# A change to a kernel

A Trainium2 kernel in raw Bass. Each change is traced through the code before it is run; then its result is given, and at the end why.

## The inputs

From the reference program:

~~~python
D_MODEL = 1024
BATCH = 1
SEQ = 512
DEPTH = 1
DEC_BATCH = 8
DEC_SEQ = 1
PAST_LEN = 2048
PAGE_SIZE = 128
M_HEADS = 4
M_HEAD_DIM = 128
M_WIDTH = M_HEADS * M_HEAD_DIM
M_CONV = 4
M_CHUNK = 64
A_HEADS = 8
A_KV_HEADS = 2
A_HEAD_DIM = 64
A_WIDTH = A_HEADS * A_HEAD_DIM
A_GROUP = A_HEADS // A_KV_HEADS
A_SCALE = A_HEAD_DIM ** -0.5
CMP_STRIDE = 16
CMP_BLOCK = 2 * CMP_STRIDE
CMP_HIDDEN = A_HEAD_DIM
SEL_BLOCK = 64
N_SEL = 16
WINDOW = 512
Q_BLOCK = 128
R_HEADS = 8
R_HEAD_DIM = 64
R_WIDTH = R_HEADS * R_HEAD_DIM
R_DECAY_RANK = 64
R_A_RANK = 64
R_GATE_RANK = 128
R_COLS = 3 * R_WIDTH + R_DECAY_RANK + R_A_RANK + R_GATE_RANK
LN_X_EPS = 64e-5
D_FF = ((-(-8 * D_MODEL // 3)) + 255) // 256 * 256
IN_SPLITS = (2 * M_WIDTH, M_WIDTH, M_WIDTH, 2 * M_HEADS,
             A_WIDTH, 6 * A_KV_HEADS * A_HEAD_DIM, 3 * A_HEADS,
             R_COLS, 3 * D_MODEL)
IN_COLS = sum(IN_SPLITS)
RMS_EPS = 1e-6
NEG = -1e30
FORCE = 1e9
~~~

The reference program's inputs, by name, type and shape:

~~~text
x_prompt: float32 [1, 512, 1024]
x_sample: float32 [8, 1, 1024]
cache_cmp_k: float32 [1, 160, 128, 2, 64]
cache_cmp_v: float32 [1, 160, 128, 2, 64]
cache_slc_k: float32 [1, 160, 128, 2, 64]
cache_slc_v: float32 [1, 160, 128, 2, 64]
cache_win_k: float32 [1, 8, 512, 2, 64]
cache_win_v: float32 [1, 8, 512, 2, 64]
state_mlstm_conv: float32 [1, 8, 3, 1024]
state_mlstm_C: float32 [1, 8, 4, 128, 128]
state_mlstm_n: float32 [1, 8, 4, 128]
state_mlstm_m: float32 [1, 8, 4]
state_rwkv_shift: float32 [1, 8, 1, 1792]
state_rwkv: float32 [1, 8, 8, 64, 64]
page_table: int32 [8, 16]
norm1_g: float32 [1, 1024]
w_in: float32 [1, 1024, 8224]
mlstm_if_bias: float32 [1, 2, 4]
mlstm_conv_w: float32 [1, 4, 1024]
mlstm_conv_b: float32 [1, 1024]
nsa_cmp_pe: float32 [1, 2, 32, 64]
nsa_cmp_w1: float32 [1, 2, 2048, 64]
nsa_cmp_w2: float32 [1, 2, 64, 64]
rwkv_mu: float32 [1, 1792]
rwkv_w0: float32 [1, 512]
rwkv_w2: float32 [1, 64, 512]
rwkv_a0: float32 [1, 512]
rwkv_a2: float32 [1, 64, 512]
rwkv_g2: float32 [1, 128, 512]
rwkv_k_k: float32 [1, 512]
rwkv_k_a: float32 [1, 512]
rwkv_r_k: float32 [1, 8, 64]
rwkv_ln_g: float32 [1, 512]
rwkv_ln_b: float32 [1, 512]
w_branch_m: float32 [1, 512, 1024]
w_branch_a: float32 [1, 512, 1024]
w_branch_r: float32 [1, 512, 1024]
w_out: float32 [1, 1024, 1024]
norm2_g: float32 [1, 1024]
w_gate_up: float32 [1, 1024, 5632]
w_down: float32 [1, 2816, 1024]
final_norm_g: float32 [1024]
~~~

## The kernel

This version passes the check below. Parts that the changes do not touch are left out, as marked.

~~~python
from contextlib import ExitStack
import concourse.bass as bass
from concourse import mybir
import numpy as np
F32 = mybir.dt.float32
I32 = mybir.dt.int32
ALU = mybir.AluOpType
ACT = mybir.ActivationFunctionType
AX = mybir.AxisListType
D, T, NS = 1024, 512, 8
TOK = T + NS
HALF = TOK // 2
KT = D // 128
MH, MD = 4, 128
NPAGE, PAGE = 16, 128
NBLK = 33
FF = 2816
FT = FF // 128
RMS_EPS, LN_EPS = 1e-6, 64e-5
NEG = -1e30
RING = 4
CH = 64
NC_ = T // CH
SCALE = 64 ** -0.5
KSCALE = MD ** -0.5
N_RWKV, N_MQK, N_MV, N_MO, N_Q, N_KV = 14, 8, 4, 4, 4, 6
# ... lines 27 to 56 left out
    at, cols, out = 0, {}, []
# ... lines 58 to 62 left out
def block_selector():
    e = np.zeros((128, NPAGE, 2, 64))
    for b in range(32):
        e[b, b // 2, b % 2] = 1.0
    return e.reshape(128, 2048)[0:32].astype(np.float32)
PRM = {}
# ... lines 69 to 73 left out
NPRM = _at
class Counts:
    def __init__(self, nc, ctx, known):
        self.nc, self.ctx, self.known, self.found, self.sems, self.count = nc, ctx, known, {}, {}, {}
    def sem(self, key):
        if key not in self.sems:
            self.sems[key] = self.ctx.enter_context(self.nc.semaphore(key))
        return self.sems[key]
    def _add(self, key, name, n):
        self.count[key] = self.count.get(key, 0) + n
        if name:
            self.found[name] = (key, self.count[key])
        return self.sem(key), n
    def step(self, engine, *name):
        return self._add(engine + "_steps", name, 1)
    def tile_done(self, g):
        return self._add("tile_done", ("tile", g), 1)
    def moved(self, name, *index, lane=""):
        return self._add(f"moved_{name}{lane}", (name, *index), 16)
    def so_far(self, engine):
        return self.sem(engine + "_steps"), self.count[engine + "_steps"]
    def at(self, *name):
        key, value = self.known[name] if self.known else ("pe_steps", 1)
        return self.sem(key), value
def v3(ap, a):
    return ap.rearrange("p (a n) -> p a n", a=a)
def build(nc, io, known, phases):
    ctx = ExitStack()
    with ctx:
        counts = Counts(nc, ctx, known)
        sem, step, tile_done, moved, so_far, at = (counts.sem, counts.step, counts.tile_done, counts.moved,
                                                   counts.so_far, counts.at)
        _, CC = constants()
        NCN = max(b for _, b in CC.values())
        def sb(name, n, dt=F32):
            return ctx.enter_context(nc.sbuf_tensor(name, [128, n], dt))
        PS = ctx.enter_context(nc.psum_tensor("PS", [128, 8, 512], F32))
# ... lines 111 to 117 left out
        def C(name, a=None):
            v = cn[:, CC[name][0]:CC[name][1]]
            return v if a is None else v3(v, a)
        def col(name, i=0):
            a = PRM[name][0] + i
            return prm[:, a:a + 1]
        def region(at, n):
            return arena[:, at:at + n]
        def tiles(ap, n):
            return v3(ap, n)
        def halves(ap):
            return v3(ap, 2)
        def pair(i):
            return PS[:, 2 * i:2 * i + 2, 0:HALF]
        XN = tiles(xn[:, :], KT)
        YR = tiles(yr[:, :], 4)
        id128 = C("ident")
        PIECES = []
        start = {}
        def plan(name, sizes):
            start[name] = len(PIECES)
            PIECES.extend(sizes)
# ... lines 140 to 147 left out
        def weight(g, k):
            s = g % RING
            return ring[:, s * 1024 + k * 128:s * 1024 + (k + 1) * 128]
        def product(pe, g, bank, src, first=True, last=True, kts=8, k0=0):
            pe.wait_ge(*at("weights", g))
            for k in range(kts):
                for half in range(2):
                    ins = nc.tensor.matmul(PS[:, 2 * bank + half, 0:HALF], weight(g, k),
                                           src[:, k0 + k, half * HALF:(half + 1) * HALF],
                                           start=first and k == 0, stop=last and k == kts - 1)
            ins.then_inc(*tile_done(g))
        def meet(eng, name, phase):
            if name + "_steps" in counts.count:
                eng.wait_ge(*so_far(name))
            eng.sem_inc(sem("phase_left"), 1)
            eng.wait_ge(sem("phase_left"), 4 * (phase + 1))
        def bones(pe, src, names, which="bones"):
            for t in range(4):
                for half in range(2):
                    ins = nc.tensor.matmul(PS[:, 2 * t + half, 0:HALF], C(which), src[:, t, half * HALF:(half + 1) * HALF],
                                           start=True, stop=True)
            ins.then_inc(*step("pe", *names))
        ALL8 = PS[:, :, 0:HALF]
        def all8(ap):
            return ap.rearrange("p (t n) -> p t n", t=8)
        X0 = tiles(region(0, KT * TOK), KT)
        SQ = tiles(region(KT * TOK, KT * TOK), KT)
        def norm_pe(pe, tag, sq):
            pe.wait_ge(*at(tag, "squares"))
            for k in range(KT):
                for half in range(2):
                    ins = nc.tensor.matmul(PS[:, 6 + half, 0:HALF], C("ones"), sq[:, k, half * HALF:(half + 1) * HALF],
                                           start=k == 0, stop=k == KT - 1)
            ins.then_inc(*step("pe", tag, "sum"))
        def norm_act(act, tag):
            act.wait_ge(*at(tag, "mean"))
            nc.scalar.activation(rs[:, :], rs[:, :], ACT.Sqrt).then_inc(*step("act", tag, "root"))
            act.wait_ge(*so_far("act"))
        def norm_dve(v, tag, src, sq, dst, gain):
            nc.vector.tensor_tensor(sq, src, src, ALU.mult).then_inc(*step("dve", tag, "squares"))
            v.wait_ge(*so_far("dve"))
            v.wait_ge(*at(tag, "sum"))
            nc.vector.tensor_scalar(halves(rs[:, :]), pair(3), 1.0 / D, RMS_EPS, ALU.mult, ALU.add).then_inc(*step("dve", tag, "mean"))
            v.wait_ge(*so_far("dve"))
            v.wait_ge(*at(tag, "root"))
            nc.vector.reciprocal(rs[:, :], rs[:, :]).then_inc(*step("dve"))
            v.wait_ge(*so_far("dve"))
            for k in range(KT):
                nc.vector.scalar_tensor_tensor(dst[:, k, :], src[:, k, :], col(gain, k), rs[:, :], ALU.mult, ALU.mult).then_inc(*step("dve", tag, "out"))
            v.wait_ge(*so_far("dve"))
        class Norm1:
            def pe(pe):
                pe.wait_ge(*at("cn"))
                norm_pe(pe, "norm1", SQ)
            def act(act):
                norm_act(act, "norm1")
            def dve(v):
                v.wait_ge(*at("x"))
                v.wait_ge(*at("cn"))
                v.wait_ge(*at("prm"))
                norm_dve(v, "norm1", X0, SQ, XN, "g1")
            def pool(p):
                p.dma_start(cn[:, :], io["cn"]).then_inc(*moved("cn"))
                p.dma_start(prm[:, :], io["prm"]).then_inc(*moved("prm"))
                p.dma_start(region(0, KT * TOK), io["x"]).then_inc(*moved("x"))
        a = 0
        def take(n):
            nonlocal a
            a += n
            return region(a - n, n)
# ... lines 218 to 224 left out
        MX = tiles(mixed, 14)
        RC = tiles(raw, 14)
        shift = small_r[:, 0:112].rearrange("p (t b) -> p t b", t=14)
        WS = small_r[:, 112:144].rearrange("p (t b) -> p t b", t=4)
        GL = small_r[:, 144:176].rearrange("p (t c) -> p t c", t=4)
        R_, K_, V_ = MX[:, 0:4, :], MX[:, 4:8, :], MX[:, 8:12, :]
        LW, AA, KK, TMP, G, BN = (tiles(r, 4) for r in (LWr, AAr, KKr, TMPr, Gr, BNr))
# ... lines 232 to 234 left out
        AR = raw[:, 0:4096].rearrange("p (t c k n) -> p t c k n", t=4, c=NC_, k=2)
        BH = tiles(raw[:, 4096:6144], 4)
        KH, CUM = tiles(KHr, 4), tiles(CUMr, 4)
        CUMc = CUMr.rearrange("p (t c n) -> p t c n", t=4, c=NC_)
        ROW = {n: rows[:, i * 2048:(i + 1) * 2048].rearrange("p (c t n) -> p c t n", c=NC_, t=4) for i, n in enumerate("vbk")}
        big = region(14 * TOK + 14 * (TOK + 1), 8192)
        MB = big[:, 0:4096].rearrange("p (c t k n) -> p c t k n", c=NC_, t=4, k=2)
        MK = big[:, 4096:8192].rearrange("p (c t k n) -> p c t k n", c=NC_, t=4, k=2)
        MTt, Tt, TTt = (mixed[:, i * 2048:(i + 1) * 2048].rearrange("p (g n) -> p g n", g=32) for i in range(3))
        Wt = CUMr.rearrange("p (g n) -> p g n", g=32)
        OFF = MB[:, :, :, 0, :].rearrange("p c t n -> p (c t) n")
        Ssr, SAr, SBr = rows[:, 0:2048], rows[:, 2048:4096], rows[:, 4096:6144]
        XU = small_r
        def sview(ap):
            return ap.rearrange("p (b t n) -> p b t n", b=NS, t=4)
        def per_bt(ap):
            return ap.rearrange("p t b -> p b t").unsqueeze(3).broadcast_to([128, NS, 4, 64])
        ST = [sb(f"rwkv_state{i}", 256) for i in range(2)]
        XS, US = sb("rwkv_x", 256), sb("rwkv_u", 256)
        def q4(ap):
            return v3(ap, 4)
        BANKS4 = [PS[:, 0:4, :], PS[:, 4:8, :]]
        def b4(ap):
            return v3(ap, 4)
        def sc(x, t):
            return x[:, :, T:TOK]
        class Rwkv:
            def pe(pe):
# ... lines 263 to 348 left out
                for c in range(NC_):
                    pe.wait_ge(*at("st", c))
                    S = q4(ST[c % 2][:, :])
# ... lines 352 to 366 left out
                    U = q4(US[:, :])
# ... lines 368 to 376 left out
                    for t in range(4):
                        for h in range(2):
# ... lines 379 to 381 left out
                            nc.tensor.matmul(PS[q, 2, n], U[q, t, :], MB[q, c, t, 1, :], start=False, stop=False)
                            ins = nc.tensor.matmul(PS[q, 2, n], ROW["v"][q, c, t, :], MK[q, c, t, 1, :], start=False, stop=True)
                    ins.then_inc(*step("pe", "y_ps", c))
                pe.wait_ge(*at("y_sb", NC_ - 1))
# ... lines 386 to 542 left out
                def wide(name):
                    return C(name).unsqueeze(1).broadcast_to([128, 32, 64])
# ... lines 545 to 590 left out
            def pool(p):
                nc.gpsimd.memset(RC[:, :, 0:1], 0.0).then_inc(*step("pool", "zero_col"))
                p.dma_start(small_r[:, 0:112], io["rwkv_shift"]).then_inc(*moved("shift"))
                p.dma_start(rows[:, 0:1024], io["lora"]).then_inc(*moved("lora"))
                p.wait_ge(*at("raw", 13))
                p.dma_start(io["o_shift"].rearrange("p (t b) -> p t b", t=14), RC[:, :, T:TOK + 1]).then_inc(*moved("shift_out"))
                p.wait_ge(*at("lora_ps", 11))
                p.dma_start(Ssr, io["rwkv_state"]).then_inc(*moved("s_rwkv"))
                p.wait_ge(*at("s_state"))
                p.dma_start(io["o_sS"], Ssr).then_inc(*moved("s_state_out"))
                p.wait_ge(*at("st", NC_))
                p.dma_start(io["o_pS"], ST[NC_ % 2][:, :]).then_inc(*moved("p_state_out"))
                for n in ("shift_out", "s_state_out", "p_state_out"):
                    p.wait_ge(*at(n))
        TOP = 37900
        ym, ya, g24 = region(TOP - 2080, 2080), region(TOP - 4160, 2080), region(TOP - 4680, TOK)
        YM, YA = tiles(ym, 4), tiles(ya, 4)
        a = 0
        qkraw = take(8 * (T + 3))
        QKR = tiles(qkraw, 8)
        SFULL = take(8 * NS * 4).rearrange("p (t b j) -> p t b j", t=8, b=NS)
# ... lines 612 to 614 left out
        QK = tiles(qkr, 8)
        MVr, MOr = take(4 * TOK), take(4 * TOK)
        MV, MO = tiles(MVr, 4), tiles(MOr, 4)
        qkt = take(8 * TOK)
        QKT = tiles(qkt, 8)
        VROW = take(2048).rearrange("p (s h v) -> p s h v", s=4, h=MH)
        KROW = take(2048).rearrange("p (s h v) -> p s h v", s=4, h=MH)
        ATT = take(2 * 512)
        NMB, EMB = take(512), take(512)
        gates = take(24 * 1 + TOK)[:, 0:TOK]
        LI, LF, GA, GB = take(TOK), take(TOK), take(TOK), take(TOK)
        CUMF, UU, MM, MS = take(T), take(T), take(T), take(T)
        ifb = take(2)
        UT = take(16).rearrange("p (s h) -> p s h", s=4)
        WEND = take(16).rearrange("p (s h) -> p s h", s=4)
# ... lines 630 to 632 left out
        BC = take(96)
        SN, KW, QN = take(32), take(32), take(64)
        rD = take(512)
        HS = take(32)
        SC = qkraw[:, 0:4096]
        VD = qkt[:, 0:4096]
        SC4 = v3(SC, 32)
        VD4 = v3(VD, 32)
        class Mlstm:
            def pe(pe):
# ... lines 643 to 653 left out
                for i in range(8):
                    src, h0 = (MV, 0) if i < 4 else (QK, 4)
                    st = i % 4
                    if i >= 4:
# ... lines 658 to 663 left out
                for h in range(MH):
                    if h == 0:
                        pe.wait_ge(*at("m_row", 6))
                        pe.wait_ge(*at("m_row", 7))
                        pe.wait_ge(*at("ut"))
                    else:
                        pe.wait_ge(*at("m_bc", h - 1))
                    nc.tensor.matmul(PS[:, 6, :], C("headsel")[0:4, h * 128:(h + 1) * 128], MM[0:4, :], start=True, stop=True)
# ... lines 672 to 710 left out
            def act(act):
# ... lines 712 to 724 left out
                for n in range(9, 17):
                    act.wait_ge(*at("tile", g0 + n))
                    if n < 13:
                        nc.scalar.copy(halves(MV[:, n - 9, :]), pair(n % 3)).then_inc(*step("act", "m_evac", n))
                    else:
                        nc.scalar.activation(halves(MO[:, n - 13, :]), pair(n % 3), ACT.Sigmoid).then_inc(*step("act", "m_evac", n))
                for t in range(8):
# ... lines 732 to 763 left out
            def dve(v):
# ... lines 765 to 767 left out
                for t in range(8):
# ... lines 769 to 777 left out
                    if t:
                        v.wait_ge(*at("qk_sig", t - 1))
                        nc.vector.scalar_tensor_tensor(QK[:, t - 1, :], QK[:, t - 1, :], 1.0 if t - 1 < 4 else KSCALE,
                                                              QKT[:, t - 1, :], ALU.mult, ALU.mult).then_inc(*step("dve", "qk", t - 1))
                v.wait_ge(*at("qk_sig", 7))
# ... lines 783 to 884 left out
            def pool(p):
                nc.gpsimd.memset(QKR[:, :, 0:3], 0.0).then_inc(*step("pool", "zero_cols"))
                p.dma_start(ifb[0:4, :], io["ifb"]).then_inc(*moved("ifb"))
                p.dma_start(convst.rearrange("p t b j -> p (t b j)")[:, 0:192], io["conv"]).then_inc(*moved("conv_in"))
                p.dma_start(m0[0:4, :], io["mm"]).then_inc(*moved("m0"))
                p.dma_start(SN, io["mn"]).then_inc(*moved("mn"))
                p.wait_ge(*at("conv_in"))
                nc.gpsimd.tensor_copy(SFULL[:, :, :, 0:3], convst).then_inc(*step("pool", "m_conv_in"))
                p.wait_ge(*at("m_stab"))
                p.dma_start(io["o_pm"], MS[0:4, T - 1:T]).then_inc(*moved("pm_out"))
                p.wait_ge(*at("convout"))
                p.dma_start(io["o_conv"], convout.rearrange("p t b j -> p (t b j)")).then_inc(*moved("conv_out"))
                p.dma_start(SC, io["mC"]).then_inc(*moved("mC"))
                n = 0
                p.wait_ge(*at("pC"))
                p.dma_start(io["o_pC"], pC).then_inc(*moved("pC_out"))
                p.dma_start(io["o_pn"], pn).then_inc(*moved("pn_out"))
                p.wait_ge(*at("s_m"))
                p.dma_start(io["o_sm"], mp[0:4, :]).then_inc(*moved("sm_out"))
                p.wait_ge(*at("sn"))
                p.dma_start(io["o_sn"], SN).then_inc(*moved("sn_out"))
                p.wait_ge(*at("sC"))
                p.dma_start(io["o_sC"], SC).then_inc(*moved("sC_out"))
                for x in ("pm_out", "conv_out", "pC_out", "pn_out", "sm_out", "sn_out", "sC_out"):
                    p.wait_ge(*at(x))
        a = 0
        Qr, KVr = take(4 * TOK), take(6 * TOK)
        Q, KV = tiles(Qr, 4), tiles(KVr, 6)
# ... lines 913 to 916 left out
        PEB = take(2)
        KEEP = a
        VR2 = take(1024).rearrange("p (b s f) -> p b s f", b=2, s=4)
        GR = take(96).rearrange("p (s n) -> p s n", s=4)
        HX, HSG = take(64), take(64)
        KC = take(32)
        VC = take(128)
        SCm, MXc, SMc = take(256), take(8), take(8)
        PTC = take(1024)
# ... lines 926 to 930 left out
        UNITS = [(qt, g, br) for qt in range(4) for g in range(2) for br in range(2)]
        KB = [(i, kb) for i, (qt, g, br) in enumerate(UNITS) for kb in range(qt + 1)]
        KB_AT = {x: n for n, x in enumerate(KB)}
        def hid_evac(eng_act, tag, src, kv, n, X, S):
            nc.scalar.activation(X, src, ACT.Identity, bias=PEB[:, kv:kv + 1]).then_inc(*step("act"))
            nc.scalar.activation(S, src, ACT.Sigmoid, bias=PEB[:, kv:kv + 1]).then_inc(*step("act", tag, "hid_parts", n))
        class Attn:
            def pe(pe):
# ... lines 939 to 981 left out
                def cmp_scores(qt):
                    for g in range(2):
                        q = slice(64 * g, 64 * g + 64)
                        for j in range(4):
                            ins = nc.tensor.matmul(PS[:, 4 + g, j * 32:j * 32 + 32], Q[q, j, qt * 128:(qt + 1) * 128],
                                                   KC[q, :], start=True, stop=True)
                    ins.then_inc(*step("pe", "cmp_ps", qt))
                    pe.wait_ge(*at("cmp_p", qt))
                    for h in range(8):
                        ins = nc.tensor.transpose(PS[0:32, 4 + h // 4, h % 4 * 128:h % 4 * 128 + 128], SCm[:, h * 32:h * 32 + 32], id128)
                    ins.then_inc(*step("pe", "cmp_pt_ps", qt))
                    pe.wait_ge(*at("cmp_pt", qt))
                def scores(i):
                    qt, g, br = UNITS[i]
                    W = (qt + 1) * 128
                    q = slice(64 * g, 64 * g + 64)
                    if i >= 1:
                        pe.wait_ge(*at("exp", i - 1))
                    for j in range(4):
                        nc.tensor.matmul(PS[:, j, 0:W], Q[q, j, qt * 128:W], KV[q, (2, 4)[br], 0:W], start=True, stop=False)
                        ins = nc.tensor.matmul(PS[:, j, qt * 128:W], id128, C("causal"), start=False, stop=True)
                    ins.then_inc(*step("pe", "sc_ps", i))
                scores(0)
                for i, (qt, g, br) in enumerate(UNITS):
# ... lines 1006 to 1014 left out
                    if br == 0:
                        if unit >= 2:
                            pe.wait_ge(*at("o_out", unit - 2))
                        nc.tensor.matmul(PS[:, o, :], VC[0:32, :], PTC[0:32, g * 512:(g + 1) * 512], start=True, stop=False)
                    pe.wait_ge(*at("p", i))
                    for kb in range(qt + 1):
# ... lines 1021 to 1026 left out
                        pe.wait_ge(*at("pt", n))
                        ins = nc.tensor.matmul(PS[:, o, :], VR2[:, br, kb, :], PTb[n % 2], start=False, stop=br == 1 and kb == qt)
                        ins.then_inc(*step("pe", "pv", n))
                pe.wait_ge(*so_far("pe"))
            def act(act):
                for n in range(10):
                    act.wait_ge(*at("tile", start["attn"] + n))
                    dst = Q[:, n, :] if n < 4 else KV[:, n - 4, :]
                    nc.scalar.copy(halves(dst), pair(n % 3)).then_inc(*step("act", "a_evac", n))
                act.wait_ge(*at("peb"))
# ... lines 1037 to 1040 left out
                for i, (qt, g, br) in enumerate(UNITS):
# ... lines 1042 to 1048 left out
                    W = (qt + 1) * 128
# ... lines 1050 to 1064 left out
            def dve(v):
# ... lines 1066 to 1109 left out
                def nb(i):
                    W = (UNITS[i][0] + 1) * 128
                    v.wait_ge(*at("sc_ps", i))
                    if i >= 2:
                        v.wait_ge(*at("exp", i - 2))
                    nc.vector.tensor_reduce(NBi[i % 2], PS[:, 0:4, 0:W], AX.X, ALU.max, negate=True).then_inc(*step("dve"))
                    v.wait_ge(*so_far("dve"))
                    nc.vector.tensor_scalar(NBi[i % 2], NBi[i % 2], SCALE, None, ALU.mult).then_inc(*step("dve", "nb", i))
                    v.wait_ge(*so_far("dve"))
                for i, (qt, g, br) in enumerate(UNITS):
# ... lines 1120 to 1129 left out
                    W = (qt + 1) * 128
# ... lines 1131 to 1143 left out
            def pool(p):
                p.dma_start(w1d.rearrange("p kv j l h -> p (kv j l h)"), io["w1d"]).then_inc(*moved("w1d"))
                p.dma_start(w1.rearrange("p kv j l h -> p (kv j l h)"), io["w1"]).then_inc(*moved("w1"))
                p.dma_start(pec, io["pe"]).then_inc(*moved("pe"))
                p.dma_start(w2, io["w2"]).then_inc(*moved("w2"))
                p.wait_ge(*at("a_evac", 9))
                p.dma_start(io["o_kv"], KVr).then_inc(*moved("kv_out"))
                p.wait_ge(*at("kv_out"))
        a = KEEP
        NSLOT = 23
        PG = [take(NPAGE * 384).rearrange("p (g k n) -> p g k n", g=NPAGE, k=3) for _ in range(2)]
        WIN = [take(1026).rearrange("p (k n) -> p k n", k=2) for _ in range(2)]
        HID = take(256)
        HSGs = take(256)
        KCs = take(128)
        QD = take(NS * 8).rearrange("p (b h) -> p b h", b=NS)
        SC_ = take(NSLOT * 64).rearrange("p (s n) -> p s n", s=NSLOT)
        VCs = take(NS * 128).rearrange("p (b f) -> p b f", b=NS)
        MXs, SMs = take(192), take(192)
        MXT = take(1)
        DGm = take(192)
        GBs = take(192)
        spent = w1d.rearrange("p kv j l h -> p (kv j l h)")
        ONEW = spent[:, 2048:4096].rearrange("p (k b f) -> p k b f", k=2, b=NS)
        BSEL = spent[:, 0:2048].rearrange("p (g n) -> p g n", g=NPAGE)
        PGRP = take(16)
        RANK, RSEL = take(NBLK), take(NBLK)
        TOP8 = take(8)
        ADDT = take(16)
        ADD = take(256).rearrange("p (g n) -> p g n", g=NPAGE)
        OUTs = take(64)
        G24D = take(192)
        tab = take(128).bitcast(I32)
        VP = [PG[i].rearrange("p g k n -> p (g k n)")[:, 0:2048].rearrange("p (g f) -> p g f", g=NPAGE) for i in range(2)]
        VPw = [PG[i].rearrange("p g k n -> p (g k n)")[:, 2048:2560].rearrange("p (g f) -> p g f", g=4) for i in range(2)]
        assert a <= TOP - 4680, a
        SLOTS = {"sel": (0, 17), "win": (17, 22), "cmp": (22, 23)}
        def bn(ap):
            return ap.rearrange("p (b h) -> p b h", b=NS)
        class Sample:
            def pe(pe):
                pe.wait_ge(*at("g24d"))
                ins = nc.tensor.matmul(PS[:, 7, 0:192], C("ones")[0:24, :], G24D[0:24, :], start=True, stop=True)
                ins.then_inc(*step("pe", "gb_ps"))
                for i, kv in enumerate((3, 5)):
                    for b in range(NS):
                        ins = nc.tensor.transpose(PS[0:1, 3 + 2 * i + b // 4, b % 4 * 128:b % 4 * 128 + 128], KV[:, kv, T + b:T + b + 1], id128)
                ins.then_inc(*step("pe", "new_v_ps"))
                pe.wait_ge(*at("new_v"))
                pe.wait_ge(*at("gb"))
                pe.wait_ge(*at("qd"))
                for b in range(NS):
                    p_ = PG[b % 2]
                    pe.wait_ge(*at("pages", b))
                    if b >= 1:
                        pe.wait_ge(*at("s_hid_parts", b - 1))
                    for kv in range(2):
                        for g in range(2):
                            q = slice(64 * g, 64 * g + 64)
                            for j in range(2):
                                for l in range(8):
                                    c = (l * 2 + g) * 8
                                    ins = nc.tensor.matmul(PS[q, kv, 1 - j:129 - j], w1[:, kv, j, l, :], p_[:, :, kv, c:c + 8],
                                                           start=j + l == 0, stop=j * 8 + l == 15, skip_group_check=True)
                    ins.then_inc(*step("pe", "s_hid_ps", b))
                    if b >= 1:
                        pe.wait_ge(*at("s_scores", b - 1))
                    for pg in range(NPAGE):
                        ins = nc.tensor.matmul(PS[:, 2, pg * 8:pg * 8 + 8], p_[:, pg, 2, :], QD[:, b, :], start=True, stop=True)
                    nc.tensor.matmul(PS[0:1, 2, 128:136], KV[:, 2, T + b:T + b + 1], QD[:, b, :], start=True, stop=True)
                    pe.wait_ge(*at("win", b))
                    for i in range(4):
                        nc.tensor.matmul(PS[:, 2, 136 + i * 8:144 + i * 8], WIN[b % 2][:, 0, i * 128:(i + 1) * 128], QD[:, b, :], start=True, stop=True)
                    ins = nc.tensor.matmul(PS[0:1, 2, 168:176], KV[:, 4, T + b:T + b + 1], QD[:, b, :], start=True, stop=True)
                    ins.then_inc(*step("pe", "s_sc_ps", b))
                    pe.wait_ge(*at("s_hid", b))
                    if b >= 1:
                        pe.wait_ge(*at("s_cmp_scores", b - 1))
                    for g in range(2):
                        q = slice(64 * g, 64 * g + 64)
                        nc.tensor.matmul(PS[q, 3, 0:127], w2[q, 0:64], HID[q, 0:127], start=True, stop=True)
                    for g in range(2):
                        q = slice(64 * g, 64 * g + 64)
                        ins = nc.tensor.matmul(PS[0:127, 4 + g, 0:64], HID[q, 128:255], w2[q, 64:128], start=True, stop=True)
                    ins.then_inc(*step("pe", "s_kvc_ps", b))
                    pe.wait_ge(*at("s_kvc", b))
                    ins = nc.tensor.matmul(PS[0:127, 6, 0:8], KCs[:, 0:127], QD[:, b, :], start=True, stop=True)
                    ins.then_inc(*step("pe", "s_cmp_ps", b))
                def softmax(br):
                    pe.wait_ge(*at("s_max", br))
                    ins = nc.tensor.transpose(PS[0:64, 0, 0:128], MXs[:, 0:64], id128)
                    ins.then_inc(*step("pe", "s_maxt_ps", br))
                    pe.wait_ge(*at("s_maxd", br))
                    ins = nc.tensor.matmul(PS[:, 1, 0:64], C("ones")[0:64, :], DGm[0:64, 0:64], start=True, stop=True)
                    ins.then_inc(*step("pe", "s_maxb_ps", br))
                    pe.wait_ge(*at("s_sum", br))
                    ins = nc.tensor.matmul(PS[:, 2, 0:64], C("ones"), SMs[:, 0:64], start=True, stop=True)
                    ins.then_inc(*step("pe", "s_sum_ps", br))
# ... lines 1242 to 1250 left out
                pe.wait_ge(*at("blocksel"))
                for pg in range(NPAGE):
                    ins = nc.tensor.matmul(PS[:, 3, pg * 16:pg * 16 + 16], BSEL[0:32, pg, :], ADDT[0:32, :], start=True, stop=True)
                ins.then_inc(*step("pe", "add_ps"))
                softmax("sel")
                softmax("win")
                pe.wait_ge(*at("s_p"))
                pe.wait_ge(*at("new_v"))
                for b in range(NS):
                    o = slice(b * 8, b * 8 + 8)
                    pe.wait_ge(*at("pages_v", b))
                    for pg in range(NPAGE):
                        nc.tensor.matmul(PS[:, 6, o], VP[b % 2][:, pg, :], SC_[:, pg, o], start=pg == 0, stop=False)
                    nc.tensor.matmul(PS[:, 6, o], ONEW[0:1, 0, b, :], SC_[0:1, 16, o], start=False, stop=False)
                    for i in range(4):
                        nc.tensor.matmul(PS[:, 6, o], VPw[b % 2][:, i, :], SC_[:, 17 + i, o], start=False, stop=False)
                    nc.tensor.matmul(PS[:, 6, o], ONEW[0:1, 1, b, :], SC_[0:1, 21, o], start=False, stop=False)
                    ins = nc.tensor.matmul(PS[:, 6, o], VCs[0:127, b, :], SC_[0:127, 22, o], start=False, stop=True)
                    ins.then_inc(*step("pe", "s_pv", b))
                pe.wait_ge(*so_far("pe"))
            def act(act):
                for b in range(NS):
                    act.wait_ge(*at("s_hid_ps", b))
                    if b >= 1:
                        act.wait_ge(*at("s_kvc_ps", b - 1))
                    for kv in range(2):
                        nc.scalar.activation(HID[:, kv * 128:kv * 128 + 127], PS[:, kv, 1:128], ACT.Identity, bias=PEB[:, kv:kv + 1]).then_inc(*step("act"))
                        nc.scalar.activation(HSGs[:, kv * 128:kv * 128 + 127], PS[:, kv, 1:128], ACT.Sigmoid, bias=PEB[:, kv:kv + 1]).then_inc(*step("act", "s_hid_parts", b))
                for br in ("cmp", "sel", "win"):
                    act.wait_ge(*at("s_sub", br))
                    a_, b_ = SLOTS[br]
                    nc.scalar.activation(SC_[:, a_:b_, :], SC_[:, a_:b_, :], ACT.Exp).then_inc(*step("act", "s_exp", br))
            def dve(v):
                nc.vector.memset(SC_, NEG).then_inc(*step("dve", "sc_zero"))
                v.wait_ge(*so_far("dve"))
                nc.vector.tensor_tensor(G24D[0:24, :].rearrange("p (r b h) -> p r b h", r=3, b=NS),
# ... lines 1287 to 1298 left out
                for b in range(NS):
                    o = slice(b * 8, b * 8 + 8)
                    v.wait_ge(*at("s_sc_ps", b))
                    nc.vector.tensor_scalar(SC_[:, 0:16, o], PS[:, 2, 0:128].rearrange("p (s h) -> p s h", s=16), SCALE, None, ALU.mult).then_inc(*step("dve"))
                    nc.vector.tensor_scalar(SC_[0:1, 16, o], PS[0:1, 2, 128:136], SCALE, None, ALU.mult).then_inc(*step("dve"))
                    nc.vector.tensor_scalar(SC_[:, 17:21, o], PS[:, 2, 136:168].rearrange("p (s h) -> p s h", s=4), SCALE, None, ALU.mult).then_inc(*step("dve"))
                    nc.vector.tensor_scalar(SC_[0:1, 21, o], PS[0:1, 2, 168:176], SCALE, None, ALU.mult).then_inc(*step("dve", "s_scores", b))
                    v.wait_ge(*at("s_hid_parts", b))
                    nc.vector.tensor_tensor(v3(HID, 2)[:, :, 0:127], v3(HID, 2)[:, :, 0:127], v3(HSGs, 2)[:, :, 0:127], ALU.mult).then_inc(*step("dve", "s_hid", b))
                    v.wait_ge(*so_far("dve"))
                    v.wait_ge(*at("s_kvc_ps", b))
                    nc.vector.tensor_copy(KCs[:, 0:127], PS[:, 3, 0:127]).then_inc(*step("dve"))
                    nc.vector.tensor_copy(v3(VCs[0:127, b, :], 2), PS[0:127, 4:6, 0:64]).then_inc(*step("dve", "s_kvc", b))
                    v.wait_ge(*at("s_cmp_ps", b))
                    nc.vector.tensor_scalar(SC_[0:127, 22, o], PS[0:127, 6, 0:8], SCALE, None, ALU.mult).then_inc(*step("dve", "s_cmp_scores", b))
                v.wait_ge(*so_far("dve"))
                nc.vector.tensor_scalar(SC_[:, 17, :], SC_[:, 17, :], C("first"), None, ALU.add).then_inc(*step("dve"))
                v.wait_ge(*so_far("dve"))
                def softmax(br, gate):
                    a_, b_ = SLOTS[br]
                    n = b_ - a_
                    S = SC_[:, a_:b_, :]
# ... lines 1321 to 1336 left out
                    if br == "cmp":
                        nc.vector.tensor_tensor(MXs[:, 64:128], SC_[:, 22, :], SMs[:, 64:128], ALU.mult).then_inc(*step("dve"))
                        v.wait_ge(*so_far("dve"))
                        nc.vector.tensor_reduce(PGRP, MXs[:, 64:128].rearrange("p (g j) -> p g j", j=4), AX.X, ALU.add).then_inc(*step("dve", "pgrp"))
# ... lines 1341 to 1366 left out
                v.wait_ge(*at("add_ps"))
                nc.vector.tensor_copy(ADD, PS[:, 3, 0:256].rearrange("p (g n) -> p g n", g=NPAGE)).then_inc(*step("dve"))
                v.wait_ge(*so_far("dve"))
                S4 = SC_[:, 0:16, :].rearrange("p s (g j) -> p s g j", j=4)
                for j in range(4):
                    nc.vector.tensor_tensor(S4[:, :, :, j], S4[:, :, :, j], ADD, ALU.add).then_inc(*step("dve"))
                v.wait_ge(*so_far("dve"))
                softmax("sel", 1)
                softmax("win", 2)
                v.wait_ge(*at("s_pv", NS - 1))
                O = PS[:, 6, 0:64].rearrange("p (b h) -> p b h", b=NS)
                for g in range(2):
                    q = slice(64 * g, 64 * g + 64)
                    nc.vector.tensor_copy(YA[q, :, T:TOK], O[q, :, 4 * g:4 * g + 4].rearrange("p b j -> p j b")).then_inc(*step("dve", "ya"))
            def pool(p):
                p.dma_start(BSEL[0:32].rearrange("p g n -> p (g n)"), io["blocksel"]).then_inc(*moved("blocksel"))
                for b in range(NS):
                    if b >= 2:
                        p.wait_ge(*at("s_sc_ps", b - 2))
                        p.wait_ge(*at("win_out", b - 2))
                    p.dma_start(WIN[b % 2][:, :, 0:512], io["win"][:, b]).then_inc(*moved("win", b, lane=b % 2))
                    nc.gpsimd.tensor_copy(WIN[b % 2][:, :, 512:513], KV[:, 4:6, T + b:T + b + 1]).then_inc(*step("pool"))
                    p.wait_ge(*so_far("pool"))
                    p.wait_ge(*at("win", b))
                    p.dma_start(io["o_winp"][b].rearrange("k p n -> p k n"), WIN[b % 2][:, :, 1:513]).then_inc(*moved("win_out", b, lane=b % 2))
                for b in (NS - 2, NS - 1):
                    p.wait_ge(*at("win_out", b))
        a = 0
        MGr = take(KT * TOK)
        MG = tiles(MGr, KT)
        SG = [take(TOK) for _ in range(2)]
        PR = [take(TOK) for _ in range(2)]
        X2r = take(KT * TOK)
        X2 = tiles(X2r, KT)
        SQ2 = take(KT * TOK)
        assert a < TOP - 4680
        BR = (YM, YA, YR)
        class Merge:
            def pe(pe):
                for i in range(24):
                    g = start["merge"] + 2 * i
                    if i >= 2:
                        pe.wait_ge(*at("gate_sig", i - 2))
                    product(pe, g, i % 2, XN)
                    if i >= 2:
                        pe.wait_ge(*at("gated", i - 2))
                    product(pe, g + 1, 2 + i % 2, BR[i % 3], kts=4)
                for m in range(8):
                    if m == 0:
                        pe.wait_ge(*at("merged"))
                    if m >= 4:
                        pe.wait_ge(*at("x2", m - 4))
                    product(pe, start["out"] + m, m % 4, MG)
                pe.wait_ge(*so_far("pe"))
            def act(act):
                for i in range(24):
                    act.wait_ge(*at("tile", start["merge"] + 2 * i))
                    if i >= 2:
                        act.wait_ge(*at("gated", i - 2))
                    nc.scalar.activation(halves(SG[i % 2]), pair(i % 2), ACT.Sigmoid).then_inc(*step("act", "gate_sig", i))
            def dve(v):
                for i in range(24):
                    m, b = i // 3, i % 3
                    v.wait_ge(*at("gate_sig", i))
                    v.wait_ge(*at("tile", start["merge"] + 2 * i + 1))
                    dst = MG[:, m, :] if b == 0 else PR[i % 2]
                    nc.vector.tensor_tensor(halves(dst), pair(2 + i % 2), halves(SG[i % 2]), ALU.mult).then_inc(*step("dve", "gated", i))
                    v.wait_ge(*so_far("dve"))
# ... lines 1435 to 1441 left out
            def pool(p):
                p.dma_start(X2r, io["x"]).then_inc(*moved("x_again"))
# ... lines 1444 to 1446 left out
        H = tiles(Hr, FT)
        SGF = [region(0, TOK), region(TOK, TOK)]
        YF = tiles(SQ2, KT)
        class Ffn:
            def pe(pe):
                norm_pe(pe, "norm2", SQ2t)
                pe.wait_ge(*at("norm2", "out"))
                for i in range(FT):
                    g = start["up"] + 2 * i
                    if i >= 2:
                        pe.wait_ge(*at("up_sig", i - 2))
                        pe.wait_ge(*at("h", i - 2))
                    product(pe, g, i % 2, XN)
                    product(pe, g + 1, 2 + i % 2, XN)
                pe.wait_ge(*at("h", FT - 1))
                for m in range(8):
                    g = start["down"] + 3 * m
                    if m >= 4:
                        pe.wait_ge(*at("x3", m - 4))
                    for i, (k0, k1) in enumerate(((0, 8), (8, 16), (16, 22))):
                        product(pe, g + i, m % 4, H, first=i == 0, last=i == 2, kts=k1 - k0, k0=k0)
                pe.wait_ge(*at("x3", 7))
                norm_pe(pe, "normf", SQ2t)
                pe.wait_ge(*so_far("pe"))
            def act(act):
                norm_act(act, "norm2")
                for i in range(FT):
                    act.wait_ge(*at("tile", start["up"] + 2 * i))
                    if i >= 2:
                        act.wait_ge(*at("h", i - 2))
                    nc.scalar.activation(halves(SGF[i % 2]), pair(i % 2), ACT.Sigmoid).then_inc(*step("act", "up_sig", i))
                norm_act(act, "normf")
# ... lines 1479 to 1491 left out
            def pool(p):
                p.wait_ge(*at("normf", "out"))
                p.dma_start(io["o_y"], xn[:, :]).then_inc(*moved("y_out"))
                p.wait_ge(*at("y_out"))
        table = {"norm1": Norm1, "rwkv": Rwkv, "mlstm": Mlstm, "attn": Attn, "sample": Sample, "merge": Merge, "ffn": Ffn}
        order = [table[n] for n in phases]
        block = ctx.enter_context(nc.Block())
        def run(eng, name, programs):
            for i, program in enumerate(programs):
                program(eng)
                meet(eng, name, i)
        LAST = {"norm1": 0, "rwkv": 14, "mlstm": 31, "attn": 41, "sample": 41, "merge": 97, "ffn": len(PIECES)}
        n_tiles = LAST[phases[-1]]
        @block.sync
        def _(sp):
            def page(b, pg):
                n_pool = io["pages"].shape[0]
                return sp.value_load(tab[0:1, b * NPAGE + pg:b * NPAGE + pg + 1], min_val=0, max_val=n_pool - 1)
            def sample_pages():
                sp.wait_ge(sem("phase_left"), 4 * 4)
                sp.dma_start(tab[0:1, :], io["table"]).then_inc(*moved("table"))
                sp.wait_ge(*at("table"))
                for b in range(NS):
                    if b >= 2:
                        sp.wait_ge(*at("s_sc_ps", b - 2))
                        sp.wait_ge(*at("s_hid_ps", b - 2))
                    for pg in range(NPAGE):
                        sp.dma_start(PG[b % 2][:, pg], io["pages"][bass.ds(page(b, pg), 1)].rearrange("a p k n -> p (a k) n")).then_inc(
                            *moved("pages", b, lane=b % 2))
                for b in range(NS):
                    if b < 2:
                        sp.wait_ge(*at("s_sc_ps", NS - 2 + b))
                        sp.wait_ge(*at("s_hid_ps", NS - 2 + b))
                    else:
                        sp.wait_ge(*at("s_pv", b - 2))
                    for pg in range(NPAGE):
                        sp.dma_start(VP[b % 2][:, pg], io["pages_v"][bass.ds(page(b, pg), 1)].rearrange("a p n -> p (a n)")).then_inc(
                            *moved("pages_v", b, lane=b % 2))
                    sp.dma_start(VPw[b % 2], io["win_v"][:, b]).then_inc(*moved("pages_v", b, lane=b % 2))
            for g in range(n_tiles):
                if g == start["merge"] + RING:
                    sample_pages()
                if g >= RING:
                    sp.wait_ge(sem("tile_done"), g - RING + 1)
                n = PIECES[g] * 128
                sp.dma_start(ring[:, g % RING * 1024:g % RING * 1024 + n], io["w"][g, :, 0:n]).then_inc(
                    *moved("weights", g, lane=g % RING))
        @block.tensor
        def _(eng):
            run(eng, "pe", [phase.pe for phase in order])
        @block.scalar
        def _(eng):
            run(eng, "act", [phase.act for phase in order])
        @block.vector
        def _(eng):
            run(eng, "dve", [phase.dve for phase in order])
        @block.gpsimd
        def _(eng):
            run(eng, "pool", [phase.pool for phase in order])
        return counts.found
OUTS = {"o_y": (128, KT * TOK), "o_kv": (128, 6 * TOK), "o_winp": (NS, 2, 128, 512),
# ... lines 1553 to 1555 left out
def pack(i):
    f = np.float32
    A = {k: np.asarray(v) for k, v in i.items()}
    def per_feature(v):
        v = v.reshape(-1, v.shape[-1] // 128, 128)
        return v.transpose(2, 1, 0).reshape(128, -1)
    w_in = A["w_in"][0]
    sizes = (1024, 512, 512, 8, 512, 768, 24, 1792, 3072)
    at = np.concatenate([[0], np.cumsum(sizes)])
# ... lines 1565 to 1569 left out
    def add(w):
        k, n = w.shape[0] // 128, w.shape[1] // 128
        t = np.zeros((n, 128, 8, 128), f)
        t[:, :, 0:k] = w.reshape(k, 128, n, 128).transpose(2, 1, 0, 3)
        tiles.append(t)
# ... lines 1575 to 1612 left out
    def chunked(c):
        c = c[0].reshape(-1, 8, 8, 2, 2, 64)
        return c.transpose(0, 3, 5, 2, 4, 1).reshape(-1, 128, 128)
    keys = A["cache_slc_k"][0].reshape(-1, 128, 128).transpose(0, 2, 1)
    vals = A["cache_slc_v"][0].reshape(-1, 128, 128)
    out["pages"] = np.stack([chunked(A["cache_cmp_k"]), chunked(A["cache_cmp_v"]), keys], 2)
    out["pages_v"] = vals
    out["win"] = np.stack([A["cache_win_k"][0].reshape(NS, 512, 128).transpose(2, 0, 1),
                           A["cache_win_v"][0].reshape(NS, 512, 128).transpose(2, 0, 1)], 2)
    out["win_v"] = A["cache_win_v"][0].reshape(NS, 4, 128, 128).transpose(2, 0, 1, 3)
    out["table"] = A["page_table"].reshape(1, 128)
    w1 = A["nsa_cmp_w1"][0].reshape(2, 2, 8, 2, 64, 64)
    out["w1"] = w1.transpose(3, 4, 0, 1, 2, 5).reshape(128, 2 * 2 * 8 * 64)
# ... lines 1626 to 1632 left out
PHASES = ("norm1", "rwkv", "mlstm", "attn", "sample", "merge", "ffn")
def kernel(**inputs):
# ... lines 1635 to 1640 left out
    for _ in range(2):
        nc = _bacc.Bacc("TRN2", target_bir_lowering=False, num_devices=1)
        arrays, io = {}, {}
        for name, a in packed.items():
            arrays["in_" + name] = a
            io[name] = nc.dram_tensor("in_" + name, a.shape, _mybir.dt.from_np(a.dtype), kind="ExternalInput").ap()
        for name, shape in OUTS.items():
            io[name] = nc.dram_tensor(name, shape, F32, kind="ExternalOutput").ap()
# ... lines 1649 to 1668 left out
~~~

## The check

Each version is built for the chip and then run in the instruction-level simulator with its race detector on. The run must end, and the outputs must be finite and agree with the reference within bounds. A version can fail by a data race, a semaphore race, a deadlock, NaN or inf, wrong values, a read of memory that it has not written, or a refusal by the build. The simulator fills memory that was never written with NaN and refuses most reads of bytes that still belong to an earlier tile. The race detector takes semaphore waits and drains, with what follows from them, as order. Queue order serves between TensorE's matmuls and transposes, except in the row-tile case below; on another engine it does not order a compute instruction's write after an earlier compute instruction's read, whatever the distance. It also counts as data races, when nothing orders them, two engines on one PSUM bank and 32-partition quadrant, reads included; two matmuls from different row tiles of one tiling mode into one bank and quadrant; and two Pool instructions in which different Q7 cores both read or both write the same 16 partitions, the cores being counted from each operand's start partition. A wait on an engine's compute instruction covers its earlier compute instructions. Most reads of SBUF or PSUM bytes last written under another tensor's name are refused, padding included.

## Change 1, to the kernel above

~~~diff
--- before.py
+++ after.py
@@ -1153,8 +1153,8 @@
         NSLOT = 23
         PG = [take(NPAGE * 384).rearrange("p (g k n) -> p g k n", g=NPAGE, k=3) for _ in range(2)]
         WIN = [take(1026).rearrange("p (k n) -> p k n", k=2) for _ in range(2)]
-        HID = take(256)
-        HSGs = take(256)
+        HIDS = take(512)
+        HID, HSGs = HIDS[:, 0:256], HIDS[:, 256:512]
         KCs = take(128)
         QD = take(NS * 8).rearrange("p (b h) -> p b h", b=NS)
         SC_ = take(NSLOT * 64).rearrange("p (s n) -> p s n", s=NSLOT)
@@ -1174,12 +1174,33 @@
         OUTs = take(64)
         G24D = take(192)
         tab = take(128).bitcast(I32)
-        VP = [PG[i].rearrange("p g k n -> p (g k n)")[:, 0:2048].rearrange("p (g f) -> p g f", g=NPAGE) for i in range(2)]
-        VPw = [PG[i].rearrange("p g k n -> p (g k n)")[:, 2048:2560].rearrange("p (g f) -> p g f", g=4) for i in range(2)]
+        NV = 6
+        VP = [PG[i // 3].rearrange("p g k n -> p (g k n)")[:, i % 3 * 2048:(i % 3 + 1) * 2048].rearrange("p (g f) -> p g f", g=NPAGE)
+              for i in range(NV)]
+        VPw = [ap.rearrange("p (g f) -> p g f", g=4) for ap in [take(512) for _ in range(NV - 1)] + [HIDS]]
         assert a <= TOP - 4680, a
         SLOTS = {"sel": (0, 17), "win": (17, 22), "cmp": (22, 23)}
         def bn(ap):
             return ap.rearrange("p (b h) -> p b h", b=NS)
+        def page(queue, b, pg):
+            n_pool = io["pages"].shape[0]
+            return bass.ds(queue.value_load(tab[0:1, b * NPAGE + pg:b * NPAGE + pg + 1], min_val=0, max_val=n_pool - 1), 1)
+        def key_pages(queue, b, lane):
+            if b >= 2:
+                queue.wait_ge(*at("s_sc_ps", b - 2))
+                queue.wait_ge(*at("s_hid_ps", b - 2))
+            for pg in range(lane, NPAGE, 2):
+                queue.dma_start(PG[b % 2][:, pg], io["pages"][page(queue, b, pg)].rearrange("a p k n -> p (a k) n")).then_inc(
+                    *moved("pages", b, lane, lane=2 * lane + b % 2))
+        def value_pages(queue, b, lane):
+            if b < NV:
+                queue.wait_ge(*at("s_sc_ps", NS - 2 + b // 3))
+                queue.wait_ge(*at("s_kvc_ps", NS - 2 + b // 3))
+            else:
+                queue.wait_ge(*at("s_pv", b - NV))
+            for pg in range(lane, NPAGE, 2):
+                queue.dma_start(VP[b % NV][:, pg], io["pages_v"][page(queue, b, pg)].rearrange("a p n -> p (a n)")).then_inc(
+                    *moved("pages_v", b, lane, lane=NV * lane + b % NV))
         class Sample:
             def pe(pe):
                 pe.wait_ge(*at("g24d"))
@@ -1194,7 +1215,8 @@
                 pe.wait_ge(*at("qd"))
                 for b in range(NS):
                     p_ = PG[b % 2]
-                    pe.wait_ge(*at("pages", b))
+                    for lane in range(2):
+                        pe.wait_ge(*at("pages", b, lane))
                     if b >= 1:
                         pe.wait_ge(*at("s_hid_parts", b - 1))
                     for kv in range(2):
@@ -1258,12 +1280,14 @@
                 pe.wait_ge(*at("new_v"))
                 for b in range(NS):
                     o = slice(b * 8, b * 8 + 8)
-                    pe.wait_ge(*at("pages_v", b))
+                    for lane in range(2):
+                        pe.wait_ge(*at("pages_v", b, lane))
+                    pe.wait_ge(*at("windows_v", b))
                     for pg in range(NPAGE):
-                        nc.tensor.matmul(PS[:, 6, o], VP[b % 2][:, pg, :], SC_[:, pg, o], start=pg == 0, stop=False)
+                        nc.tensor.matmul(PS[:, 6, o], VP[b % NV][:, pg, :], SC_[:, pg, o], start=pg == 0, stop=False)
                     nc.tensor.matmul(PS[:, 6, o], ONEW[0:1, 0, b, :], SC_[0:1, 16, o], start=False, stop=False)
                     for i in range(4):
-                        nc.tensor.matmul(PS[:, 6, o], VPw[b % 2][:, i, :], SC_[:, 17 + i, o], start=False, stop=False)
+                        nc.tensor.matmul(PS[:, 6, o], VPw[b % NV][:, i, :], SC_[:, 17 + i, o], start=False, stop=False)
                     nc.tensor.matmul(PS[:, 6, o], ONEW[0:1, 1, b, :], SC_[0:1, 21, o], start=False, stop=False)
                     ins = nc.tensor.matmul(PS[:, 6, o], VCs[0:127, b, :], SC_[0:127, 22, o], start=False, stop=True)
                     ins.then_inc(*step("pe", "s_pv", b))
@@ -1380,15 +1404,18 @@
                     nc.vector.tensor_copy(YA[q, :, T:TOK], O[q, :, 4 * g:4 * g + 4].rearrange("p b j -> p j b")).then_inc(*step("dve", "ya"))
             def pool(p):
                 p.dma_start(BSEL[0:32].rearrange("p g n -> p (g n)"), io["blocksel"]).then_inc(*moved("blocksel"))
+                p.wait_ge(*at("table"))
                 for b in range(NS):
+                    key_pages(p, b, 1)
                     if b >= 2:
-                        p.wait_ge(*at("s_sc_ps", b - 2))
                         p.wait_ge(*at("win_out", b - 2))
                     p.dma_start(WIN[b % 2][:, :, 0:512], io["win"][:, b]).then_inc(*moved("win", b, lane=b % 2))
                     nc.gpsimd.tensor_copy(WIN[b % 2][:, :, 512:513], KV[:, 4:6, T + b:T + b + 1]).then_inc(*step("pool"))
                     p.wait_ge(*so_far("pool"))
                     p.wait_ge(*at("win", b))
                     p.dma_start(io["o_winp"][b].rearrange("k p n -> p k n"), WIN[b % 2][:, :, 1:513]).then_inc(*moved("win_out", b, lane=b % 2))
+                for b in range(NS):
+                    value_pages(p, b, 1)
                 for b in (NS - 2, NS - 1):
                     p.wait_ge(*at("win_out", b))
         a = 0
@@ -1504,30 +1531,15 @@
         n_tiles = LAST[phases[-1]]
         @block.sync
         def _(sp):
-            def page(b, pg):
-                n_pool = io["pages"].shape[0]
-                return sp.value_load(tab[0:1, b * NPAGE + pg:b * NPAGE + pg + 1], min_val=0, max_val=n_pool - 1)
             def sample_pages():
                 sp.wait_ge(sem("phase_left"), 4 * 4)
                 sp.dma_start(tab[0:1, :], io["table"]).then_inc(*moved("table"))
                 sp.wait_ge(*at("table"))
                 for b in range(NS):
-                    if b >= 2:
-                        sp.wait_ge(*at("s_sc_ps", b - 2))
-                        sp.wait_ge(*at("s_hid_ps", b - 2))
-                    for pg in range(NPAGE):
-                        sp.dma_start(PG[b % 2][:, pg], io["pages"][bass.ds(page(b, pg), 1)].rearrange("a p k n -> p (a k) n")).then_inc(
-                            *moved("pages", b, lane=b % 2))
+                    key_pages(sp, b, 0)
                 for b in range(NS):
-                    if b < 2:
-                        sp.wait_ge(*at("s_sc_ps", NS - 2 + b))
-                        sp.wait_ge(*at("s_hid_ps", NS - 2 + b))
-                    else:
-                        sp.wait_ge(*at("s_pv", b - 2))
-                    for pg in range(NPAGE):
-                        sp.dma_start(VP[b % 2][:, pg], io["pages_v"][bass.ds(page(b, pg), 1)].rearrange("a p n -> p (a n)")).then_inc(
-                            *moved("pages_v", b, lane=b % 2))
-                    sp.dma_start(VPw[b % 2], io["win_v"][:, b]).then_inc(*moved("pages_v", b, lane=b % 2))
+                    value_pages(sp, b, 0)
+                    sp.dma_start(VPw[b % NV], io["win_v"][:, b]).then_inc(*moved("windows_v", b, lane=b % NV))
             for g in range(n_tiles):
                 if g == start["merge"] + RING:
                     sample_pages()
~~~

### Trace

1. The hunks in order.
- Hunk 1: `HID` and `HSGs` become halves of one `HIDS = take(512)`.
- Hunk 2: `VP` goes from two slots to `NV = 6`, three in each `PG` buffer. `VPw` becomes five new 512-column takes plus `HIDS`. `page`, `key_pages` and `value_pages` become shared helpers that take a queue, the last two a lane as well.
- Hunk 3: PE waits on `pages` for two lanes.
- Hunk 4: PE waits on `pages_v` for two lanes and on `windows_v`, and indexes slots by `b % NV`.
- Hunk 5: Pool waits on `table`, issues odd key pages ahead of each window and odd value pages at the end; one `s_sc_ps` wait is removed.
- Hunk 6: SP issues the even pages and the value windows; the old `page` and the old waits are removed.

2. Hunk 1 shapes. `HID` is 256 columns, so `v3(HID, 2)[:, :, 0:127]` still splits into 2 x 128. Two takes of 256 equal one take of 512, so every later offset up to `tab` stays where it was.

3. Slot geometry. One `PG` is 16*384 = 6144 columns = 3*2048. `VP[0..2]` cover 0-2047, 2048-4095 and 4096-6143 of `PG[0]`; `VP[3..5]` do the same in `PG[1]`. The old `VPw` lived at 2048:2560 of `PG` and would now overlap `VP[1]`, but it has moved out. `HIDS` viewed as 4 x 128 matches `io["win_v"][:, b]`, [128, 4, 128]. No overlap among the twelve views.

4. Space. Is `assert a <= TOP - 4680`, which is 33220, still met? From `KEEP` the Sample takes are 12288 (PG) + 2052 + 512 + 128 + 64 + 1472 + 1024 + 384 + 1 + 192 + 192 + 16 + 66 + 8 + 16 + 256 + 64 + 192 + 128 = 19055, plus 5*512 = 2560, giving 21615. `KEEP` is 2080 + 3120 + 2 plus takes in left-out lines. `spent` implies about 4096 for `w1d`, and `w1`, indexed `kv, j, l, h`, is 2*2*8*64 = 2048; with `w2` at 128 columns that makes 11474, and the sum is 33089. That leaves 131 columns for `pec` and anything else in the left-out takes. The total cannot be formed exactly. Reusing `HIDS` for the sixth window saves 512 columns, without which this sum would already exceed the limit. This stays an open, tight risk and not a finding.

5. Key pages: can a load overwrite a page still being read? `key_pages` for b=2 waits for `s_sc_ps` 0 and `s_hid_ps` 0, on SP and on Pool alike. PE's reads of `p_` end with the 16 score matmuls, before `s_sc_ps`. Likewise b=7 waits for b=5. For b=0 and 1 the buffers were free once SP passed `phase_left` 16. Pool enters Sample only after its own wait of 16 in `meet`, and it also waits on `table`. Lane 0 writes pg 0, 2, ..., 14 and lane 1 writes 1, 3, ..., 15: all 16, disjoint.

6. Key semaphores. `moved("pages", b, lane, lane=2 * lane + b % 2)` gives keys moved_pages0 and 1 for SP and 2 and 3 for Pool, each fed by one queue. Eight DMAs add 128 per trip: b=0 is met at 128, b=2 at 256, b=6 at 512. Could b=2 increments meet the wait for 128? They are issued after `s_sc_ps` 0, which PE raises after passing both b=0 waits. The threshold needs all eight in-flight loads, and nothing else is in flight on that key. The Trainium skill's DMA page says only the full increment means that all data landed, and full sums are what PE waits for.

7. Value pages, first trips. b=0..2 wait for `NS - 2 + b // 3` = 6 and b=3..5 for 7. `PG[0]` was last read by b=6 and `PG[1]` by b=7, and `s_sc_ps` covers both reading groups. For b=0..2, is PE at b=7 still reading `PG[1]`? Yes, but these slots are in `PG[0]`. Trips b=6 and 7 reuse slots 0 and 1 and wait for `s_pv` 0 and 1; the last reader of slot 0 is the b=0 group that ends in `s_pv` 0. Closed by `queue.wait_ge(*at("s_pv", b - NV))`.

8. Value semaphores. Keys are `NV * lane + b % NV`: 0-5 on SP, 6-11 on Pool. b=0 is met at 128 and b=6 at 256, and the second set is issued only after `s_pv` 0, which follows both PE waits for b=0. `windows_v` uses lanes 0-5: 16, then 32 for b=6 and 7. The b=6 window is issued after SP's `value_pages(sp, 6, 0)` has waited for `s_pv` 0, so the earlier wait is over. Names "moved_pages_v0" and "moved_pages0" do not collide, nor do "moved_windows_v" and "moved_win". Eighteen extra semaphores are needed; the hardware has 256, and the printed keys come nowhere near it.

9. The window in `HIDS`. b=5 writes `VPw[5]` over `HID` and `HSGs`. Who last touches them? ACT writes both halves for b=7; DVE reads both and writes `HID`, raising `s_hid` 7 after waiting for `s_hid_parts`; PE waits for `s_hid` 7 and reads `HID` in the matmuls ending in `s_kvc_ps` 7. SP waits for `s_kvc_ps` 7 at b=3, before it issues the b=5 window. An `s_sc_ps` wait alone would not have been enough, since those matmuls precede `s_hid`. ACT makes no later `HID` write: its next loop works on `SC_`. This closes by transitivity through PE.

10. The five fresh windows. Their bytes are the earlier phase's arena; SP writes them after all four phases have left, and PE reads them only after `windows_v`. They carry the same arena tensor name. On phase exit PE has waited for every value load, and Merge starts only after `meet`.

11. Page table on Pool. `tab` is written by SP's DMA with `moved("table")`; Pool waits for the full increment before any `value_load`. Nothing printed rewrites `tab` in Sample. Pool-issued loads with a run-time DRAM offset need neither cast nor transpose, so SWDGE suits them. Each load is 128 runs of 1536 or 512 bytes, well formed.

12. The removed `p.wait_ge(*at("s_sc_ps", b - 2))`: is `WIN[b % 2]` still protected? `key_pages(p, b, 1)` just above performs that wait for b>=2, and `win_out` b-2 remains. So the window DMA and the `tensor_copy` of column 512 are both still ordered.

13. Deadlock. Pool at b=2 needs `s_sc_ps` 0, which needs `win` 0 and lane-1 pages 0, both issued earlier by Pool, plus lane 0 from SP. Trip 7 needs `s_sc_ps` 5, so `win` 5, issued. SP reaches `sample_pages` at g = merge+4; the preceding wait, at merge+3, asks for 41 + 3 - 4 + 1 = 41 finished tiles, all before merge. Pool waits for `table`, and SP's `phase_left` 16 includes Pool's increment from before Sample. In the tail, b=6 on both queues needs `s_pv` 0, which needs slot 0 from both lanes and window 0, all issued before. PE reaches it after the softmaxes; `blocksel` was issued first by Pool. No cycle. The softmax lines are partly left out.

14. Operands on PE. `VP[b % NV][:, pg, :]` is 128 x 128 and the PSUM bank-6 accumulation is unchanged, with one `start` per b.

15. Weighing. No unordered access or short count was found. The riskiest new access is the b=5 window over `HIDS`, closed by the `s_kvc_ps` wait in `value_pages`. The remaining doubt is the space assertion, whose total rests partly on left-out lines. The forecast is a pass.

Verdict before the run: it passes the check (chance of passing: 86 in 100).

### Result

The version passed the check.

## Why change 1 passed

A near version failed with a semaphore race:

~~~text
SemaphoreRace: PE (I-6867) waits for semaphore $111 moved_windows_v >= 16, which can be met by SP (I-1163) (incremented it to 16) and also by SP (I-1738) (incremented it to 96): on hardware the wait may pass after either.
~~~

From that version to this one:

~~~diff
--- before.py
+++ after.py
@@ -1540,5 +1540,5 @@
                 for b in range(NS):
                     value_pages(sp, b, 0)
-                    sp.dma_start(VPw[b % NV], io["win_v"][:, b]).then_inc(*moved("windows_v", b))
+                    sp.dma_start(VPw[b % NV], io["win_v"][:, b]).then_inc(*moved("windows_v", b, lane=b % NV))
             for g in range(n_tiles):
                 if g == start["merge"] + RING:
~~~

The value windows could most easily have broken. SP issues up to six of them before PE has consumed any: `value_pages` holds b=0..5 only on `s_sc_ps` and `s_kvc_ps` of trips 6 and 7, and only b=6 and 7 wait for `s_pv`. The line that keeps the count sound is `*moved("windows_v", b, lane=b % NV)`: six semaphores, each with one window in flight. The lane-0 key gets 16 from b=0, and its next 16 from b=6, issued after SP has waited for `s_pv` 0, so after PE's wait for b=0.

The near version has `*moved("windows_v", b)`, one semaphore for all windows. Its message shows PE's wait for `moved_windows_v >= 16` being met by one SP increment to 16 and by another that brings it to 96, which is 6 × 16: six windows outstanding together. The skill's DMA page gives the rule: with two DMAs in flight on one semaphore, a later DMA's early engine completions can fill the count before the earlier one has landed, so each in-flight slot needs its own. On a chip PE could then read a stale window (not run).

The trace in hindsight. Step 8 decided it: `windows_v` "uses lanes 0-5: 16, then 32 for b=6 and 7", with the second increment behind `s_pv` 0. That holds when recounted, as do 128 and 256 for the pages (8 × 16 per trip). Step 9 rightly closes the `HIDS` reuse through `s_kvc_ps` 7. Step 4's sum of 33089 against 33220 recounts, but it rested on left-out takes and a guess at the size of `w1d`; the pass settles that the build's space assertion held. Step 13 rested in part on left-out softmax lines; the pass settles that the run ends. Step 15 named the `HIDS` window as riskiest; the near version shows the window's semaphore lane to be at least as fragile.

To carry over. When a change deepens a DMA ring from two slots to six, count how many DMAs can be outstanding per semaphore before the first consumer's wait, and check that every stream, the small one included, has a semaphore per slot, unless each increment that a wait does not count is ordered after that wait or after the increments that it counted.
